# A change to a kernel

A Trainium2 kernel in Tile. Each change is traced through the code before it is run; then its result is given, and at the end why.

## The inputs

From the reference program:

~~~python
D_MODEL = 1024
BATCH = 1
SEQ = 512
DEPTH = 2
GRID_W = 64
CTX_LEN = 256
HEAD_DIM = 64
N_HEADS_A = 8
N_KV_A = 2
N_HEADS_B = 8
N_HEADS_C = 8
N_KV_C = 2
MIX_WIDTH = HEAD_DIM * (N_HEADS_A + N_HEADS_B + N_HEADS_C)
Q_BLOCK = 128
NB_ROWS = 8
NB_COLS = 16
WINDOW = 128
ROPE_THETA = 10000.0
EPS = 1e-6
IN_SIZES = (
    N_HEADS_A * HEAD_DIM, N_KV_A * HEAD_DIM, N_KV_A * HEAD_DIM,
    N_HEADS_B * HEAD_DIM, N_HEADS_B * HEAD_DIM, N_HEADS_B * HEAD_DIM,
    N_HEADS_C * HEAD_DIM, N_KV_C * HEAD_DIM, N_KV_C * HEAD_DIM,
    MIX_WIDTH,
)
IN_WIDTH = sum(IN_SIZES)
kernel_name = "hybrid_parallel_groups_flow_backbone"
_drawn_inputs = setup_inputs
def setup_inputs(seed: int = 0) -> dict:
    key = jax.random.key(seed)
    ks = jax.random.split(key, 14)
    f32 = jnp.float32
    n_rel = (2 * NB_ROWS - 1, 2 * NB_COLS - 1)
    return {
        "x": jax.random.normal(ks[0], (BATCH, SEQ, D_MODEL), f32),
        "c": jax.random.normal(ks[1], (BATCH, D_MODEL), f32),
        "ctx": jax.random.normal(ks[2], (BATCH, CTX_LEN, D_MODEL), f32),
        "c_ctx": jax.random.normal(ks[3], (D_MODEL,), f32),
        "norm_w": 1.0 + 0.05 * jax.random.normal(ks[4], (DEPTH, D_MODEL), f32),
        "ada_w": jax.random.normal(ks[5], (DEPTH, D_MODEL, 3 * D_MODEL), f32) * D_MODEL ** -0.5,
        "ada_b": 0.02 * jax.random.normal(ks[6], (DEPTH, 3 * D_MODEL), f32),
        "w_in": jax.random.normal(ks[7], (DEPTH, D_MODEL, IN_WIDTH), f32) * D_MODEL ** -0.5,
        "w_out": jax.random.normal(ks[8], (DEPTH, MIX_WIDTH, D_MODEL), f32) * MIX_WIDTH ** -0.5,
        "q_norm_a": 1.0 + 0.05 * jax.random.normal(ks[9], (DEPTH, HEAD_DIM), f32),
        "k_norm_a": 1.0 + 0.05 * jax.random.normal(ks[10], (DEPTH, HEAD_DIM), f32),
        "rpb_b": 0.1 * jax.random.normal(ks[11], (DEPTH, N_HEADS_B) + n_rel, f32),
        "sink_c": 0.5 * jax.random.normal(ks[12], (DEPTH, N_HEADS_C), f32),
        "final_norm_w": 1.0 + 0.05 * jax.random.normal(ks[13], (D_MODEL,), f32),
    }
def setup_inputs(seed=0):
    import zlib
    import numpy as np
    out = dict(_drawn_inputs(seed))
    spreads = {}
    factors = {'norm_w': 2.723,
     'ada_b': 2.702,
     'q_norm_a': 8.0,
     'k_norm_a': 8.0,
     'rpb_b': 8.0,
     'sink_c': 64.0}
    for name, (base, spread) in spreads.items():
        noise = np.random.default_rng([zlib.crc32(name.encode()), seed]).standard_normal(out[name].shape)
        drawn = base * np.exp(spread * noise) if base else spread * noise
        out[name] = __import__('jax').numpy.asarray(drawn.astype(out[name].dtype))
    for name, factor in factors.items():
        out[name] = (out[name] * factor).astype(out[name].dtype)
    return out
~~~

## The kernel

This version passes the check below. Parts that the changes do not touch are left out, as marked.

~~~python
from contextlib import ExitStack
import numpy as np
import concourse.bacc as bacc
import concourse.bass as bass
import concourse.tile as tile
from concourse import mybir
from concourse.bass_utils import run_bass_kernel_spmd
from concourse.masks import make_identity
F32 = mybir.dt.float32
F32R = mybir.dt.float32r
BF16 = mybir.dt.bfloat16
AF = mybir.ActivationFunctionType
OP = mybir.AluOpType
AX = mybir.AxisListType
PSUM = bass.MemoryType.PSUM
D = 1024
KT = 8
NT = 512
NCX = 256
NA = NT + NCX
HD = 64
FT = 12
EPS = 1e-6
NEG = -1.0e30
RPB = 8 * 15 * 31
RPAD = 32
FT_ORDER = (4, 5, 6, 7, 0, 8, 1, 9, 2, 10, 3, 11)
PLAN = [(None, [("g", 0), ("b", 0), ("v", 0)], (0, 18)),
# ... lines 29 to 39 left out
KEEP = 3
LATER = (5, 6, 7)
AT_ONCE = (2, 3)
RSPAN = 7 * 31 + 48
CFG = dict(lead=6.0, hp=600, hpf=600, pj=2, T=2, O=1, P=5, qt=5, kt=4, vt=4, gt=3, wh=5, ws=3, pt=3, bm=2, tA=1, OT=1, u=1, tl=1, ab="pj", tR=1, map={}, ada=2, h0=300, h1=1000, a0=9, H=2, hr=0, cp="A", cv="A", w0="D", w1="D", w2=(("D", "D"), ("D", "D")), hb="D", ws_="P")
WT_A_KV, WT_A, WT_BV, WT_BG = 0, 1, 5, 7
WF_BQ, WF_BK, WF_CQ, WF_CK, WF_CV, WF_CG = 0, 4, 8, 12, 13, 14
SM_C, SM_NW, SM_AB, SM_FW = 0, 16, 32, 80
SM_N = 88
BC_QN, BC_KN, BC_SINK = 0, 128, 256
BC_N = 272
EN = dict(qdk="D", q0="D", q1="P", q2="P", q3="P", cqlo="P", cklo="P", ckcp="D", cr0="P", cr1="P", cr2="P", sq="D", spl="DP", fin="P", tab="P")
def body(tc, xT, small, bcast, rpb, adaw, adat, wt, wf, wo, trigA, trigC, mskB, mskC, outT):
    nc = tc.nc
    es = ExitStack()
    const = es.enter_context(tc.tile_pool(name="const", bufs=1))
    wpool = es.enter_context(tc.tile_pool(name="w", bufs=CFG["wh"]))
    hpool = es.enter_context(tc.tile_pool(name="h", bufs=16))
    qkv = es.enter_context(tc.tile_pool(name="qkv", bufs=1))
    dram = es.enter_context(tc.tile_pool(name="dram", bufs=1, space=bass.MemoryType.DRAM))
    ps = es.enter_context(tc.tile_pool(name="ps", bufs=1, space=PSUM))
    ident = const.tile([128, 128], F32)
    make_identity(nc, ident)
    identr = const.tile([128, 128], F32R)
    nc.vector.tensor_copy(identr, ident)
    sm = const.tile([128, SM_N], F32)
    nc.sync.dma_start(sm, small)
    bc = const.tile([128, BC_N], F32)
    nc.sync.dma_start(bc, bass.AP(tensor=bcast.tensor, offset=bcast.offset, ap=[[0, 128], [1, BC_N]]))
    ones = const.tile([128, 2], F32)
    nc.vector.memset(ones, 1.0)
    mhalf = const.tile([128, 8], F32)
    nc.vector.memset(mhalf, -0.5)
    onesw = const.tile([128, 64], F32)
    nc.vector.memset(onesw, 1.0)
    negsink = const.tile([128, 16], F32)
    nc.vector.tensor_scalar(negsink, bc[:, BC_SINK:BC_SINK + 16], -1.0, None, op0=OP.mult)
    def pj():
        return ps.tile([128, 512], F32, name="pj", bufs=CFG["pj"])
    Sbig = ps.tile([128, 1536], F32)
    def psT():
        return ps.tile([128, 512], F32, name="T", bufs=CFG["T"])
    def after(inst, name):
        tc.add_manual_dep(inst.ins, name, mybir.DependencyInfo(mybir.DependencyClass.NoSync,
                                                               mybir.DependencyReason.DATA), reason="bank")
    Obig = ps.tile([128, 512], F32)
    opv = {"half": 0}
    def psO():
        return Obig
    def half_O():
        opv["half"] ^= 1
        return Obig[:, 256 * opv["half"]:256 * opv["half"] + 256]
    silu_c = const.tile([128, KT, 2], F32)
    th_c = const.tile([128, KT, 2], F32)
# ... lines 94 to 97 left out
    modT = {(l, t): const.tile([128, KT, 2], F32, name=f"mod{l}_{t}") for l in range(2) for t in range(3)}
    ADA = [((0, 1, j), (0, 0, j)) for j in range(KT)]
    ADA += [((l, t, j), (l, t, j + 1)) for l, t in ((0, 2), (1, 1)) for j in range(0, KT, 2)]
    DOT_AT = {(1, 0): 0, (1, 2): 8}
    spread = dram.tile([128, 2 * D], F32, name="spread")
    def spread_silu(i, pool):
        T = psT()
        for k in range(4):
            nc.tensor.transpose(T[:, k * 128:(k + 1) * 128],
                                silu_c[:, 4 * (i % 2) + k, i // 2:i // 2 + 1].to_broadcast([128, 128]), ident)
        sb = pool.tile([128, 512], F32, name="spr", bufs=2)
        nc.scalar.activation(sb, T, AF.Copy)
        nc.sync.dma_start(spread[:, i * 512:(i + 1) * 512], sb)
    def aside(to, src):
        i = nc.sync.dma_start(to, src)
        if pace["sp"]:
            after(i, pace["sp"])
    def dot(l, third, j, s, half, w, row, pool):
        m = modT[l, third][:, j, s:s + 1]
        n = row.shape[-1]
        junk = pool.tile([128, n], BF16, name=f"junk{n}", tag="adasb" if pool is wpool else f"junk{n}", bufs=1)
        c = SM_AB + l * 24 + third * 8 + j
        return nc.vector.tensor_tensor_reduce(out=junk, in0=w, in1=row, op0=OP.mult, op1=OP.add, scale=1.0,
                                              scalar=m if half else sm[:, c:c + 1], accum_out=m)
    class Dots:
        def __init__(self):
            self.jobs = [(h, j) for h in range(2) for j in range(KT)]
            self.n = self.at = self.wait = 0
            self.room = [qkv.tile([128, 3, 512], F32, name="dots", tag="vt", bufs=CFG["vt"]) for _ in range(2)]
            self.rows(0)
            for _ in range(3):
                self.load()
        def load(self):
            if self.n < len(self.jobs):
                half, j = self.jobs[self.n]
                aside(self.slot(self.n), adat[DOT_AT[1, 2] + j, :, half * 512:half * 512 + 512])
                self.n += 1
        def rows(self, half):
            aside(self.room[0][:, 0], spread[:, half * 512:half * 512 + 512])
        def slot(self, n):
            n %= 4
            return self.room[n > 0][:, n - 1 if n else 2]
# ... lines 140 to 152 left out
    def ada_load(k, pool, tag, bufs):
        sts = []
        for half in range(2):
            st = pool.tile([128, 4, 256], F32, name="ada", tag=tag, bufs=bufs)
            nc.sync.dma_start(st, adaw[k, half])
            sts.append(st)
        return sts
    def ada(k, sts, bank):
# ... lines 161 to 170 left out
        sb = wpool.tile([128, 256], F32, name="adasb", bufs=1)
# ... lines 172 to 186 left out
    abw = const.tile([128, 2, 2, KT], F32)
# ... lines 188 to 194 left out
    def split(src, shape, room=None):
        hi, lo = room or [wpool.tile([128, 512], F32R, name=n) for n in ("wh", "wl")]
        nc.scalar.activation(hi, src, AF.Copy)
        wlo["n"] += 1
        eng = nc.vector if wlo["by"][wlo["n"] % len(wlo["by"])] == "D" else nc.gpsimd
        eng.tensor_sub(lo, src, hi.bitcast(F32))
        a, b = shape
        return hi.rearrange("p (a b) -> p a b", a=a), lo.rearrange("p (a b) -> p a b", a=a)
    def load_w1(dram_ap, i, shape):
        st = wpool.tile([128, 512], F32, name="ws", bufs=CFG["ws"])
        pace["sp"] = nc.sync.dma_start(st, dram_ap[:, i * 512:(i + 1) * 512]).ins.name
        return split(st, shape)
    def load_w(dram_ap, shape):
        return [load_w1(dram_ap, i, shape) for i in range(2)]
    def load_wf(l, s):
        return load_w(wf[l, s], (4, 128))
    def load_wt(l, s):
        return load_w(wt[l, s, 0], (2, 256)) + load_w(wt[l, s, 1], (2, 256))
    hh, hl = {}, {}
    turn = {}
    def en(kind):
        turn[kind] = turn.get(kind, -1) + 1
        return nc.vector if EN[kind][turn[kind] % len(EN[kind])] == "D" else nc.gpsimd
    def cols(h, c0, n):
        return h[0][:, c0:c0 + n] if c0 < NT else h[1][:, c0 - NT:c0 - NT + n]
    def new_hL():
        t = hpool.tile([128, 64 + NT], F32R, name="hL")
        return t[:, 64:64 + NT], t
    def new_h():
        lat, wide = new_hL()
        return [lat, hpool.tile([128, NCX], F32R, name="hC"), wide]
    def wrap_h(kt):
        for h in (hh, hl):
            t = h[kt][2]
            nc.scalar.activation(t[:, 0:64], t[:, NT:NT + 64].bitcast(F32), AF.Copy)
    def paced(mm, i):
        if i % 3 == 0 and pace["at"]:
            after(mm, pace["at"])
    def off_tile(h, t):
        return h[2][:, t * 128:t * 128 + 128] if t < 4 else cols(h, t * 128, 128)
# ... lines 235 to 237 left out
        for c0, n in ((0, NT), (NT, NCX)):
# ... lines 239 to 253 left out
    behind = {}
    def proj_t(l, s, tiles, bank, done, tok=None):
        tok = tok or (lambda h, t: cols(h, t * 128, 128))
        banks = early.pop(("t", s), None)
# ... lines 258 to 272 left out
    def add_sq(sums, x, kt, n, pool, bank=psO):
        sq = pool.tile([128, NT], F32, name="sq", bufs=3)
# ... lines 275 to 285 left out
    def rstd_rows(pss, n, pool, out):
        k = n // 128
        rstd = pool.tile([128, 4], F32, name="rstd", bufs=3)
        i = nc.vector.tensor_scalar(rstd[:, 0:k], pss[:, 0:2 * k].rearrange("p (t s) -> p t s", s=2)[:, :, 0],
                                    1.0 / D, EPS, op0=OP.mult, op1=OP.add)
        behind["rstd"] = i.ins.name
        i = nc.gpsimd.tensor_tensor(rstd[:, 0:k], rstd[:, 0:k], mhalf[:, 0:k], op=OP.pow)
        behind["pow"] = i.ins.name
        if out is None:
            return rstd
        rstd_across(rstd, n, out)
        return out
    def rstd_across(rstd, n, out):
        return [nc.tensor.transpose(out[:, t * 128:(t + 1) * 128], rstd[:, t:t + 1].to_broadcast([128, 128]), ident)
                for t in range(n // 128)]
    xsrc = {0: [xT[kt * 128:(kt + 1) * 128, :] for kt in range(KT)]}
    SETS = ((0, NT), (NT, NA))
    with tc.tile_pool(name="p0", bufs=1, reuse_waits="tile") as p0:
        xs = {}
        rb = {}
        def load_x(s):
            c0, c1 = SETS[s]
            for kt in range(KT):
                x = p0.tile([128, c1 - c0], F32, name=f"x{s}", bufs=8)
                nc.sync.dma_start(x, xT[kt * 128:(kt + 1) * 128, c0:c1])
                xs[s, kt] = x
        def norm_x(s):
            n = SETS[s][1] - SETS[s][0]
            sums = []
            for kt in range(KT):
                add_sq(sums, xs[s, kt], kt, n, p0, lambda: Obig[:, s * 8:])
            r = p0.tile([128, n], F32, name=f"rb{s}")
            nc.scalar.activation(r, rstd_rows(sums[1], n, p0, Sbig[:, s * 512:s * 512 + n])[:, 0:n], AF.Copy)
            rb[s] = r
        def make_h(kt, s):
            A, B = [modT[0, t][:, kt, s:s + 1] for t in (1, 0)]
            n = SETS[s][1] - SETS[s][0]
            x = xs[s, kt]
            nc.vector.scalar_tensor_tensor(x, x, A, rb[s], op0=OP.mult, op1=OP.mult)
            nc.scalar.activation(hh[kt][s], x, AF.Identity, bias=B)
            if kt % 2 == s:
                nc.vector.scalar_tensor_tensor(hl[kt][s], x, B, hh[kt][s].bitcast(F32), op0=OP.add, op1=OP.subtract)
            else:
                nc.gpsimd.tensor_scalar(x, x, B, None, op0=OP.add)
                nc.gpsimd.tensor_sub(hl[kt][s], x, hh[kt][s].bitcast(F32))
# ... lines 331 to 339 left out
        def part(key, out, a, b, kt, i):
            begin = kt == 0 and key not in opened
            mm = nc.tensor.matmul(out, a, b, start=begin, stop=(kt == KT - 1 and i == 2), skip_group_check=True)
            if begin:
                opened[key] = mm
            elif kt == 0:
                after(mm, opened[key].ins.name)
# ... lines 347 to 374 left out
    def newQ():
        return qkv.tile([128, NA], F32R, name="qt", bufs=CFG["qt"])
    def newK():
        return qkv.tile([128, 2, NA], F32R, name="kt", bufs=CFG["kt"])
    def newV():
        return qkv.tile([128, 6, 2, 2, 64], F32R, name="vt", bufs=CFG["vt"])
    def new_u(j):
        if j in (7, 8):
            t = newK()
            return [[(0, t[:, x])] for x in range(2)]
        if j == 9:
            t = qkv.tile([128, 2, NA], F32R, name="ut", tag="vt", bufs=CFG["vt"])
            return [[(0, t[:, x])] for x in range(2)]
        if j == 10:
            return [[(0, newQ())] for x in range(2)]
        return [[(0, a), (NT, b)] for a, b, _ in (new_h(), new_h())]
    def split_u(t, uf, n, k, end=False):
        for (c0, hi), (_, lo) in zip(*t):
            c1 = min(n, c0 + hi.shape[-1])
            if c0 < n:
                nc.scalar.activation(hi[:, 0:c1 - c0], uf[:, c0:c1], AF.Copy)
                (nc.vector if end else en("spl")).tensor_sub(lo[:, 0:c1 - c0], uf[:, c0:c1], hi[:, 0:c1 - c0].bitcast(F32))
    def reload(l, j, pool):
        n = NT if l else NA
        ft = FT_ORDER[j]
        uf = pool.tile([128, NA], F32, name="uf", tag="gt", bufs=CFG["gt"])
        t = new_u(j)
        nc.sync.dma_start(uf[:, 0:n], udram[l, ft][:, 0:n])
        split_u(t, uf, n, j)
        ua[0][ft], ua[1][ft] = t
    def ucols(t, c0, n):
        b, tile_ = [x for x in t if x[0] <= c0][-1]
        return tile_[:, c0 - b:c0 - b + n]
    def load_wo(l, d, room=None):
        w = {}
        for i in (1, 0, 2):
            st = wpool.tile([128, 512], F32, name="ws", bufs=CFG["ws"])
            pace["sp"] = nc.sync.dma_start(st, wo[l, d, i]).ins.name
            w[i] = split(st, (4, 128), room and room())
        return w
    def out_mm(p, w, ft, c0, n, behind_mm=None):
        wh, wl = w[ft // 4]
        r = ft % 4
        for i, (a, b) in enumerate(((wh, 0), (wh, 1), (wl, 0))):
            mm = nc.tensor.matmul(p[:, 0:n], a[:, r, :], ucols(ua[b][ft], c0, n),
                                  start=(ft == FT_ORDER[0] and i == 0), stop=(ft == FT_ORDER[-1] and i == 2))
            if i == 0 and (behind_mm or pace["at"]):
                after(mm, behind_mm or pace["at"])
# ... lines 423 to 437 left out
    for l in range(2):
        last = l == 1
        with tc.tile_pool(name=f"p1_{l}", bufs=1, reuse_waits="tile") as p1:
            mixers(tc, nc, l, last, p1, ps, const, dict(locals()))
        with tc.tile_pool(name=f"p2_{l}", bufs=1, reuse_waits="tile") as p2:
            gate = modT[l, 2]
            banks = {"n": 0}
            def out_bank():
                banks["n"] += 1
                return out_banks[(banks["n"] + 1) % len(out_banks)]()
            def kept():
                t = p2.tile([128, 2, 512], F32R, name="kept", tag="room", bufs=3 * len(LATER))
                return t[:, 0], t[:, 1]
            def block(d, s, xs, sums, w):
                c0, c1 = SETS[s]
                n = c1 - c0
                xr = p2.tile([128, NT], F32, name="xr", bufs=3)
# ... lines 455 to 463 left out
                x = p2.tile([128, n], F32, name=f"xn{s}", bufs=8)
# ... lines 465 to 467 left out
                if s == 0:
                    xd = dram.tile([128, NT], F32, name=f"x1_{d}")
# ... lines 470 to 473 left out
            def normed(kt, s, y, rb, behind=None):
# ... lines 475 to 481 left out
                for h in (hh, hl):
                    if s:
                        h[kt][1] = hpool.tile([128, n], F32R, name="hC")
                    else:
                        h[kt][0], h[kt][2] = new_hL()
                B = modT[1, 0][:, kt, s:s + 1]
# ... lines 488 to 491 left out
            def scale_out(X, out, fw, c0, n, rb, k):
                e = nc.scalar if c0 else nc.sync
                keep = p2.tile([128, n], F32, name="rbl", bufs=2)
# ... lines 495 to 507 left out
            def finish_result():
                X = p2.tile([128, KT, NT], F32, name="X")
                sums = None
                for d in range(KT):
                    xr = p2.tile([128, NT], F32, name="xr", bufs=3)
# ... lines 513 to 526 left out
                    sq = p2.tile([128, NT], F32, name="sq", bufs=3)
# ... lines 528 to 548 left out
                for g_i, (c0, n, bank, b2) in enumerate(parts):
# ... lines 550 to 557 left out
                    sq = p2.tile([128, n], F32, name=f"sqp{g_i}")
# ... lines 559 to 576 left out
            def dot_begin():
                for s in range(2):
                    rows.append(p2.tile([128, D], F32, name="row", tag="room", bufs=3 * len(LATER)))
                    aside(rows[s], spread[:, s * D:(s + 1) * D])
                dot_load(0)
                dot_load(1)
            def dot_load(j):
                if j < KT:
                    dw[j] = p2.tile([128, D], F32, name="dw", tag="room", bufs=3 * len(LATER))
                    aside(dw[j], adat[DOT_AT[1, 0] + j])
            def dot_step(j):
                if j < KT:
                    for s in range(2):
                        dot(1, 0, j, s, 0, dw[j], rows[s], p2)
                    dot_load(j + 2)
            dn = {"n": 0}
            def dot_next():
                dot_step(dn["n"])
                dn["n"] += 1
            def factors(s):
                n = SETS[s][1] - SETS[s][0]
                rb = rstd_rows(sums[s][1], n, p2, psT())
                if s == 0:
                    keep = p2.tile([128, NT], F32, name="rbl")
                    nc.scalar.activation(keep, rb, AF.Copy)
                    rb = keep
                made[s] = [(xs[s][d], rb) for d in range(KT)]
            held = {}
            ws_ = {}
            def load_next(d):
                if d < KT and d not in heads:
                    ws_[d] = load_wo(l, d, kept if d in LATER else None)
            n_dots = {(2, 0): 1, (2, 1): 1, (3, 0): 1, (3, 1): 2, (4, 0): 3}
            def out_block(d, s, w):
                block(d, s, xs[s], sums[s], w)
                for _ in range(n_dots.get((d, s), 0)):
                    dot_next()
# ... lines 614 to 634 left out
def mixers(tc, nc, l, last, p1, ps, const, env):
# ... lines 636 to 644 left out
    def slot(name, dt=F32):
        tag = CFG["map"].get(name, name)
        return p1.tile([128, NA], dt, name=name, tag=tag, bufs=CFG[tag])
    newQ, newK, newV = [g_[k] for k in ("newQ", "newK", "newV")]
    def newG():
        return slot("gt")
    turns = {}
    def copy(out, src, kind):
        n = turns[kind] = turns.get(kind, -1) + 1
        if CFG[kind][n % len(CFG[kind])] == "A":
            nc.scalar.activation(out, src, AF.Copy)
        else:
            nc.vector.tensor_copy(out, src)
    tabs = {}
    def tables_a(l, j):
        base = slot("P").rearrange("p (c t f) -> p c t f", c=2, f=64)
        nc.sync.dma_start(base, trigA)
        nw = p1.tile([128, 64], F32, name="nw", bufs=1)
        off = (BC_QN, BC_KN)[j]
        nc.vector.tensor_scalar(nw, bc[:, off + l * 64:off + l * 64 + 64], 0.125 if j == 0 else 1.0, None,
                                op0=OP.mult)
        for c in range(2):
            t = tabs["qk"[j], c] = p1.tile([128, 6, 64], F32, name=f"tab{j}{c}", tag=f"tab{c}" if j else f"tabq{c}", bufs=1)
            en("tab").tensor_mul(t, base[:, c], nw[:, None, :].to_broadcast([128, 6, 64]))
    def rope_a(p, t2, j, e):
        src = p[:, :, 0:128].rearrange("p t (h f) -> p t h f", h=2)
        if e is nc.gpsimd:
            qs = p1.tile([128, 4, 64], F32, name="qs", bufs=2)
            nc.scalar.activation(qs.rearrange("p (t h) f -> p t h f", t=2), src, AF.Copy)
            src = qs.rearrange("p (t h) f -> p t h f", t=2)
        sq = p1.tile([128, 4, 64], F32, name="tA", bufs=CFG["tA"])
        t1 = p1.tile([128, 4, 64], F32, name="tC", bufs=1)
        t2_ = p1.tile([128, 4, 64], F32, name="tB", bufs=CFG["tA"])
# ... lines 678 to 685 left out
        ss = p1.tile([128, 4], F32, name="ssA", bufs=2)
# ... lines 687 to 693 left out
    def a_kv(bank):
        kd = [newK() for _ in range(2)]
        V = newV()
        def done(p, t2):
# ... lines 698 to 701 left out
            for t in range(2):
                qd = p1.tile([128, 2, 2, 2, 64], F32R, name="qd", bufs=2)
# ... lines 704 to 706 left out
                T = psT()
# ... lines 708 to 711 left out
                for h in range(2):
                    nc.scalar.activation(kd[h][:, :, (t2 + t) * 128:(t2 + t + 1) * 128],
                                         T[:, h * 256:(h + 1) * 256].rearrange("p (x c) -> p x c", x=2), AF.Copy)
        yield from proj_t(l, WT_A_KV, 6, bank, done)
        return kd, V
    def v_copy(V, src, t2):
        src = src.rearrange("p t (h f) -> p t h f", h=2)
        hi = V[:, t2:t2 + 2, :, 0, :]
        copy(hi, src, "cv")
        nc.vector.tensor_sub(V[:, t2:t2 + 2, :, 1, :], src, hi.bitcast(F32))
    def g_silu(G, p, t2, off=128):
        src = p[:, :, off:off + 128]
        th = p1.tile([128, 2, 128], F32, name="th", bufs=1)
        nc.scalar.activation(th, src, AF.Tanh, scale=0.5)
        nc.vector.scalar_tensor_tensor(G[:, t2 * 128:(t2 + 2) * 128].rearrange("p (t c) -> p t c", t=2), th, 1.0,
                                       src, op0=OP.add, op1=OP.mult)
    def a_pair(i, bank):
        Q = [newQ() for _ in range(2)]
        G = newG()
        def done(p, t2):
# ... lines 732 to 734 left out
            g_silu(G, p, t2)
            t1 = next(r)
            qd = p1.tile([128, 4, 128], F32R, name="qd", bufs=2)
            nc.scalar.activation(qd[:, :, 0:64], t1, AF.Copy)
            e.tensor_sub(qd[:, :, 64:128], t1, qd[:, :, 0:64].bitcast(F32))
            T = psT()
            for t in range(2):
                for h in range(2):
                    nc.tensor.transpose(T[:, (2 * h + t) * 128:(2 * h + t + 1) * 128].bitcast(F32R),
                                        qd[:, 2 * t + h], identr)
            for h in range(2):
                nc.scalar.activation(Q[h][:, t2 * 128:(t2 + 2) * 128], T[:, h * 256:(h + 1) * 256], AF.Copy)
        yield from proj_t(l, WT_A + i, nq, bank, done)
        return Q, G
    def b_qk(i, bank):
        Q = [newQ() for _ in range(2)]
        def done_q(p, c0, n):
            for h in range(2):
                o, x = 64 * h, 64 * (1 - h)
                nc.scalar.activation(Q[h][o:o + 64, c0:c0 + n], p[o:o + 64], AF.Copy, scale=0.125)
                nc.vector.scalar_tensor_tensor(Q[h][x:x + 64, c0:c0 + n], p[o:o + 64], 0.125,
                                               Q[h][o:o + 64, c0:c0 + n].bitcast(F32),
                                               op0=OP.mult, op1=OP.subtract)
        yield from proj_f(l, WF_BQ + i, need_cq, bank, done_q)
        K = [newK() for _ in range(2)]
        def done_k(p, c0, n):
            for h in range(2):
                o, x = 64 * h, 64 * (1 - h)
                k = K[h]
                nc.scalar.activation(k[o:o + 64, 0, c0:c0 + n], p[o:o + 64], AF.Copy)
                nc.vector.tensor_sub(k[o:o + 64, 1, c0:c0 + n], p[o:o + 64], k[o:o + 64, 0, c0:c0 + n].bitcast(F32))
                nc.vector.tensor_copy(k[x:x + 64, :, c0:c0 + n], k[o:o + 64, :, c0:c0 + n].bitcast(F32))
        yield from proj_f(l, WF_BK + i, True, bank, done_k)
        return Q, K
    def b_v(m, bank):
        V = [newV() for _ in range(2)]
        def done(p, t2):
            for x in range(2):
                v_copy(V[x], p[:, :, x * 128:x * 128 + 128], t2)
        yield from proj_t(l, WT_BV + m, 6, bank, done, g_["off_tile"])
        return V
    def b_g(m, bank):
        G = [newG() for _ in range(2)]
        def done(p, t2):
            for x in range(2):
                g_silu(G[x], p, t2, x * 128)
        yield from proj_t(l, WT_BG + m, nq, bank, done)
        return G
    def tables_c():
        for c in range(2):
            t = p1.tile([128, NT], F32, name=f"tabx{c}", tag=f"tab{c}", bufs=1)
            nc.sync.dma_start(t, trigC[c])
            tabs["C", c] = t
    def rowmajor(ap):
        return ap.rearrange("p (r c) -> p c r", r=8)
    def colmajor(ap):
        return ap.rearrange("p (c r) -> p c r", r=8)
    def rope_c(s, scale, need_ctx, bank):
        q = p1.tile([128, NT], F32, name="tA", bufs=CFG["tA"])
        r = slot("tR")
        def done(p, c0, n):
            if c0:
                nc.scalar.activation(r[:, NT:NA], p, AF.Copy, scale=scale)
            else:
                nc.scalar.activation(rowmajor(q), colmajor(p), AF.Copy, scale=scale)
        yield from proj_f(l, s, need_ctx, bank, done)
        sw = p1.tile([128, NT], F32, name="tB", bufs=CFG["tA"])
# ... lines 802 to 807 left out
    def c_q(i, bank):
        r = yield from rope_c(WF_CQ + i, 0.125, need_cq, bank)
        Q = [newQ() for _ in range(2)]
        for h in range(2):
            o, x = 64 * h, 64 * (1 - h)
            nc.scalar.activation(Q[h][o:o + 64, 0:ncol], r[o:o + 64, 0:ncol], AF.Copy)
            en("cqlo").tensor_sub(Q[h][x:x + 64, 0:ncol], r[o:o + 64, 0:ncol], Q[h][o:o + 64, 0:ncol].bitcast(F32))
        return Q
    def c_kv(bank):
        r = yield from rope_c(WF_CK, 1.0, True, bank)
        K = [newK() for _ in range(2)]
# ... lines 819 to 825 left out
        def done(p, c0, n):
            if c0:
                nc.scalar.activation(v[:, NT:NA], p, AF.Copy)
            else:
                nc.scalar.activation(rowmajor(v[:, 0:NT]), colmajor(p), AF.Copy)
        yield from proj_f(l, WF_CV, True, bank, done)
        V = newV()
        for t2 in range(0, 6, 2):
            T = psT()
# ... lines 835 to 838 left out
    def c_g(i, bank):
        G = p1.tile([128, NA], F32, name="gc", tag="bm", bufs=CFG["bm"])
        def done(p, c0, n):
            th = p1.tile([128, NT], F32, name="th", bufs=1)
            nc.scalar.activation(th[:, 0:n], p, AF.Tanh, scale=0.5)
            nc.vector.scalar_tensor_tensor(G[:, c0:c0 + n], th[:, 0:n], 1.0, p, op0=OP.add, op1=OP.mult)
        yield from proj_f(l, WF_CG + i, need_cq, bank, done)
        return G
    def c_pair(i, bank):
        Q = yield from c_q(i, bank)
        G = yield from c_g(i, bank)
        return Q, G
    def newP():
        return slot("P")
    def pt_copy(T, n):
        hi = p1.tile([128, 512], F32R, name="pth", bufs=CFG["pt"])
        lo = p1.tile([128, 512], F32R, name="ptl", bufs=CFG["pt"])
        copy(hi[:, 0:n], T[:, 0:n], "cp")
        i = nc.vector.tensor_sub(lo[:, 0:n], T[:, 0:n], hi[:, 0:n].bitcast(F32))
        pace["dve"] = i.ins.name
        return hi, lo
    def mul(*args, **kw):
        m = nc.tensor.matmul(*args, **kw)
        pace["pe"] = m.ins.name
        return m
    def turn(*args, **kw):
        m = nc.tensor.transpose(*args, **kw)
        pace["pe"] = m.ins.name
        return m
    def pv(O, v, pt, o, c0, n, first, final):
        for x in range(2):
            a = mul(O if c0 is None else O[:, c0:c0 + n], v, pt[x][:, o:o + n], start=first and x == 0,
                                 stop=final and x == 1, skip_group_check=True)
            if first and x == 0 and "last" in opv:
                after(a, opv["last"])
            if final and x == 1:
                opv["last"] = a.ins.name
    def o_out(O, OT, h, c0, n):
        tmp = p1.tile([64, 512], F32, name="otmp", bufs=1)
        nc.scalar.activation(tmp[:, 0:n], O[64:128, 0:n], AF.Copy)
        nc.vector.tensor_add(OT[64 * h:64 * h + 64, c0:c0 + n], O[0:64, 0:n], tmp[:, 0:n])
    third = {"n": 2}
    def sbank():
        k = third["n"] = (third["n"] + 1) % 3
        return Sbig[:, k * 512:(k + 1) * 512]
    class Unit:
        def __init__(self, c, h, K, v, sink=None, bm=None, tiles=()):
            self.c, self.h, self.Q, self.K, self.v, self.sink, self.bm, self.tiles = \
                c, h, c["Q"][h], K, v, sink, bm, tiles
        def stat(self, name, i, n=1):
            if name not in self.c:
                self.c[name] = p1.tile([128, 12], F32, name=name, bufs=2)
            return self.c[name][:, self.h * 6 + i:self.h * 6 + i + n]
        def OT(self):
            if "OT" not in self.c:
                self.c["OT"] = slot("OT")
            return self.c["OT"]
    def ahead(steps):
        late = None
        for turns, sums, t in steps:
            pt = turns()
            yield t
            if late:
                late[0](late[1])
                yield late[2]
            late = sums, pt, t
        late[0](late[1])
        yield late[2]
    class CtxUnit(Unit):
        def scores(self):
            S = Sbig[:, 0:512]
            for t in range(2):
                for x in range(2):
                    mul(S[:, t * 256:(t + 1) * 256], self.Q[:, NT + t * 128:NT + (t + 1) * 128],
                                     self.K[:, x, NT:NA], start=(t == 0 and x == 0), stop=(x == 1),
                                     skip_group_check=True)
            nm = self.stat("negm", 4, 2)
            nc.vector.tensor_reduce(nm, S[:, 0:512].rearrange("p (t c) -> p t c", t=2), axis=AX.X, op=OP.max,
                                    negate=True)
            if self.sink is not None:
                nc.vector.tensor_scalar(nm, nm, self.sink, None, op0=OP.min)
            self.P = newP()
            for t in range(2):
                nc.scalar.activation(self.P[:, t * 256:(t + 1) * 256], S[:, t * 256:(t + 1) * 256], AF.Exp,
                                     bias=self.stat("negm", 4 + t), accum_out=self.stat("sums", 4 + t))
            yield 0.45
        def values(self):
            T = psT()
            for kb in range(2):
                for t in range(2):
                    turn(T[:, (2 * kb + t) * 128:(2 * kb + t + 1) * 128],
                                        self.P[:, t * 256 + kb * 128:t * 256 + (kb + 1) * 128], ident)
            pt = pt_copy(T, 512)
            yield 0.45
            O = half_O()
            for kb in range(2):
                pv(O, self.v(4 + kb), pt, kb * 256, 0, 256, kb == 0, kb == 1)
            o_out(O, self.OT(), self.h, NT, NCX)
            yield 0.45
    class GlobalUnit(Unit):
        def scores(self):
            self.P = []
            for i in self.tiles:
                cx, loc = ((512, 0), (768, 1024))[i % 2]
                for c0, c1, o in ((NT, NA, cx), (0, NT, loc)):
                    for x in range(2):
                        mul(Sbig[:, o:o + c1 - c0], self.Q[:, i * 128:(i + 1) * 128],
                                         self.K[:, x, c0:c1], start=(x == 0), stop=(x == 1), skip_group_check=True)
                yield 0.65
            for i in self.tiles:
                S = Sbig[:, 768 * (i % 2):768 * (i % 2) + 768]
                nm = self.stat("negm", i)
                nc.vector.tensor_reduce(nm, S, axis=AX.X, op=OP.max, negate=True)
                P = newP()
                nc.scalar.activation(P, S, AF.Exp, bias=nm, accum_out=self.stat("sums", i))
                self.P.append(P)
                yield 0
        def values(self):
            O = half_O()
            def turns(k2):
                T = psT()
                for k in range(2):
                    for j in range(2):
                        o = ((k2 + k + 2) % 6 if j else k2 + k) * 128
                        turn(T[:, (2 * k + j) * 128:(2 * k + j + 1) * 128], self.P[j][:, o:o + 128], ident)
                return pt_copy(T, 512)
            def sums(k2, pt):
                for k in range(2):
                    pv(O, self.v(k2 + k), pt, k * 256, 0, 256, k2 + k == 0, k2 + k == 5)
            yield from ahead([(lambda k2=k2: turns(k2), lambda pt, k2=k2: sums(k2, pt), 0.45) for k2 in range(0, 6, 2)])
            o_out(O, self.OT(), self.h, self.tiles[0] * 128, 256)
    KS = [(0, 1), (0, 1, 2), (1, 2, 3), (2, 3)]
    class BandUnit(Unit):
        def scores(self):
            self.P, self.pos = {}, {}
            place = {1: (128, 128, 512), 2: (768, 1024, 768), 0: (0, 0, 256), 3: (1024, 1280, 1024)}
            for pair in ((1, 2), (0, 3)):
                for i in pair:
                    ks = KS[i]
                    nl = 128 * len(ks)
                    s0, loc, cx = place[i]
                    q = self.Q[:, i * 128:(i + 1) * 128]
                    for x in range(2):
                        mul(Sbig[:, cx:cx + 256], q, self.K[:, x, NT:NA],
                                         start=(x == 0), stop=(x == 1), skip_group_check=True)
                        mul(Sbig[:, loc:loc + nl], q, self.K[:, x, ks[0] * 128:ks[0] * 128 + nl],
                                         start=(x == 0 and nl > 256), stop=(x == 1), skip_group_check=True)
                    yield (nl + 256) * 2 / 2400
                for i in pair:
                    ks = KS[i]
                    s0, loc, cx = place[i]
                    n = 128 * len(ks) + 256
                    nm = self.stat("negm", i)
                    P = newP()
                    nc.vector.tensor_tensor_reduce(out=P[:, 0:n], in0=Sbig[:, s0:s0 + n], in1=self.bm()(i),
                                                   op0=OP.add, op1=OP.min, scale=-1.0,
                                                   scalar=self.sink if self.sink is not None else 3.0e38, accum_out=nm)
                    nc.scalar.activation(P[:, 0:n], P[:, 0:n], AF.Exp, bias=nm, scale=-1.0,
                                         accum_out=self.stat("sums", i))
                    self.P[i] = P
                    d = {kb: loc - s0 + 128 * j for j, kb in enumerate(ks)}
                    d[4], d[5] = cx - s0, cx - s0 + 128
                    self.pos[i] = d
                    yield 0
        def values(self):
            O = psO()
            for n, kb in enumerate((4, 5, 0, 1, 2, 3)):
                qs = [i for i in range(4) if kb in self.pos[i]]
                T = psT()
                for j, i in enumerate(qs):
                    o = self.pos[i][kb]
                    turn(T[:, j * 128:(j + 1) * 128], self.P[i][:, o:o + 128], ident)
                k = len(qs) * 128
                pt = pt_copy(T, k)
                yield k / 1200
                pv(O, self.v(kb), pt, 0, qs[0] * 128, k, n == 0, n == 5)
                yield k / 1200
            o_out(O, self.OT(), self.h, 0, NT)
    class NearUnit(Unit):
        PLAN = {1: (64, 0, 0, 256, {1: 0, 2: 128, 4: 256, 5: 384}),
# ... lines 1019 to 1021 left out
        def scores(self):
            self.P = {}
            for i in (1, 2, 0, 3):
                k0, p0, loc, cx, _ = self.PLAN[i]
                nl = min(256, NT - k0, 128 * i + 192)
                S = sbank()
                q = self.Q[:, i * 128:(i + 1) * 128]
                for x in range(2):
                    a = mul(S[:, cx:cx + 256], q, self.K[:, x, NT:NA], start=(x == 0), stop=(x == 1),
                                         skip_group_check=True)
                    b = mul(S[:, loc:loc + nl], q, self.K[:, x, k0:k0 + nl], start=False,
                                         stop=(x == 1), skip_group_check=True)
                    if x == 0:
                        after(b, a.ins.name)
                yield (nl + 256) * 2 / 2400
                n = nl + 256
                nm = self.stat("negm", i)
                P = newP()
                if n < 512:
                    z = 0 if p0 else n
                    nc.gpsimd.memset(P[:, z:z + 64], 0.0)
                nc.vector.tensor_tensor_reduce(out=P[:, p0:p0 + n], in0=S[:, 0:n], in1=self.bm()(i), op0=OP.add,
                                               op1=OP.min, scale=-1.0, scalar=3.0e38, accum_out=nm)
                nc.scalar.activation(P[:, p0:p0 + n], P[:, p0:p0 + n], AF.Exp, bias=nm, scale=-1.0,
                                     accum_out=self.stat("sums", i))
                self.P[i] = P
                yield 0
        def values(self):
            O = psO()
            for n, kb in enumerate((4, 5, 1, 2, 3, 0)):
                qs = [i for i in range(4) if kb in self.PLAN[i][4]]
                T = psT()
                for j, i in enumerate(qs):
                    o = self.PLAN[i][4][kb]
                    turn(T[:, j * 128:(j + 1) * 128], self.P[i][:, o:o + 128], ident)
                k = len(qs) * 128
                pt = pt_copy(T, k)
                yield k / 1200
                out = O[:, qs[0] * 128:qs[0] * 128 + k] if kb else O.rearrange("p (t c) -> p t c", t=4)[:, 0:4:3]
                pv(out, self.v(kb), pt, 0, None, k, n == 0, n == 5)
                yield k / 1200
            o_out(O, self.OT(), self.h, 0, NT)
    def units(kind, i, Q, K, V, G, extra):
        c = dict(kind=kind, i=i, Q=Q, G=G)
        out = []
        for h in range(2):
            if kind == "B":
                vh, k, sink = h, K[h], None
                box = []
                def bm(h=h, box=box):
                    if not box:
                        box.append(extra(2 * i + h))
                    return box[0]
            else:
                vh = i // 2
                k = K[vh]
                j = l * 8 + 2 * i + h
                sink = negsink[:, j:j + 1] if kind == "C" else None
                bm = (lambda: extra)
            v = lambda kb, vh=vh: V[:, kb, vh].rearrange("p x f -> p (x f)")
            if kind == "A":
                out += [GlobalUnit(c, h, k, v, tiles=t) for t in ((0, 1), (2, 3))]
            else:
                out.append((NearUnit if kind == "B" else BandUnit)(c, h, k, v, sink, bm))
            if not last:
                out.append(CtxUnit(c, h, k, v, sink))
        return c, out
    def finish(c, end=False):
        kind, i, G, OT, sums, negm = [c[k] for k in ("kind", "i", "G", "OT", "sums", "negm")]
        if callable(G):
            G = G()
        if kind == "C":
            ex = p1.tile([128, 12], F32, name="ex", bufs=2)
            for h in range(2):
                j = BC_SINK + l * 8 + 2 * i + h
                nc.scalar.activation(ex[:, h * 6:h * 6 + nq], negm[:, h * 6:h * 6 + nq], AF.Exp, bias=bc[:, j:j + 1])
                nc.vector.tensor_add(sums[:, h * 6:h * 6 + nq], sums[:, h * 6:h * 6 + nq], ex[:, h * 6:h * 6 + nq])
        rec = p1.tile([128, 2, 6], F32, name="rec", bufs=2)
        nc.vector.reciprocal(rec[:, :, 0:nq], sums.rearrange("p (h t) -> p h t", h=2)[:, :, 0:nq])
        if kind == "C":
            R = slot("tR")
        else:
            R = G
        R = R.rearrange("p (t h f) -> p t h f", h=2, f=64)
        u = slot("u")
        ft = {"A": 0, "B": 4, "C": 8}[kind] + i
        if end:
            nc.vector.tensor_copy(R[:, 0:nq], rec[:, :, 0:nq].rearrange("p h t -> p t h")[:, :, :, None]
# ... lines 1110 to 1114 left out
        for c0, n in ((0, 4), (4, nq - 4)):
            if not n:
                continue
            T = psT()
# ... lines 1119 to 1136 left out
        else:
            d = dram.tile([128, NA], F32, name=f"u{l}_{ft}")
# ... lines 1139 to 1141 left out
    def chain(gens):
        for g in gens:
            yield from g
    def attend(pair):
        if pair is not None:
            c, us = pair
            for n, un in enumerate(us):
                sc = un.scores()
                yield from zipped(chain(pend), sc)
                pend.clear()
                pend.append(un.values())
            pend.append(finish(c, c["kind"] == "C" and c["i"] == 3))
# ... lines 1154 to 1196 left out
    def bias_b():
        def make(h):
            w = p1.tile([128, RSPAN], F32, name="wr", bufs=1)
# ... lines 1200 to 1202 left out
            BM = p1.tile([128, 1152], F32, name="bm", bufs=CFG["bm"])
            nc.sync.dma_start(BM, mskB)
            def fill(o, n, col):
                src = bass.AP(tensor=w.tensor, offset=w.offset + 264 - col, ap=[w.ap[0], [-1, n // 8], [-31, 8]])
                b = BM[:, o:o + n].rearrange("p (c r) -> p c r", r=8)
                nc.gpsimd.tensor_add(b, src, b)
# ... lines 1209 to 1211 left out
            def bm(i):
                return BM[:, (0, 448, 448, 704)[i]:(448, 960, 960, 1152)[i]]
            return bm
        return make
    def bias_c():
        m = p1.tile([128, 896], F32, name="msk", tag="bm", bufs=CFG["bm"])
        nc.sync.dma_start(m, mskC)
        def bm(i):
            return m[:, (384, 256, 0, 0)[i]:(896, 896, 640, 512)[i]]
        return bm
    ada_jobs = list(range(KT, len(ADA))) if l == 0 else []
    ada_next = []
    def ada_pre():
        if ada_jobs:
            job = ada_jobs.pop(0)
            ada_next.append((job, ada_load(job, g_["qkv"], "vt", CFG["vt"])))
    dots = []
    def one_piece():
        if last:
            if not dots:
                dots.append(g_["Dots"]())
            dots[0].step()
        elif ada_next:
            job, sts = ada_next.pop(0)
            ada(job, sts, pj)
            ada_pre()
# ... lines 1238 to 1253 left out
    TA = {"A": 16.5, "B": 12.5, "C": 12.5, None: 1.0}
    TC = 0.0 if last else 2.7
# ... lines 1256 to 1260 left out
    def any_bank():
        k = free["n"]
        free["n"] = (k + 1) % (7 if last else 4)
        return psT() if k < 2 else pj() if k < 4 else Sbig[:, (k - 4) * 512:(k - 3) * 512]
# ... lines 1265 to 1269 left out
    def work(items, bank):
        for k, i in items:
            made[k, i] = yield from make[k](i, bank)
# ... lines 1273 to 1275 left out
    for pair, items, n_ada in PLAN:
        if pair is None and not last:
            items = items[1:] + items[:1]
        if pair is not None:
            kind, i = pair
            if kind == "B":
                Q, K = made["b", i]
                prev = units("B", i, Q, K, made["v", i // 2][i % 2], lambda i=i: made["g", i // 2][i % 2], bmb)
            else:
                Q, G = made[kind.lower(), i]
                K, V = made[kind.lower() + "kv", 0]
# ... lines 1287 to 1297 left out
    Q, G = made["c", 3]
    K, V = made["ckv", 0]
    prev = units("C", 3, Q, K, V, G, bmc)
    def rest():
        yield from attend(prev)
        yield from chain(pend)
    def urgent(gen):
        while True:
            with tc.high_priority(offset=CFG["hr"]):
                try:
                    x = next(gen)
                except StopIteration:
                    return
            yield x
# ... lines 1312 to 1329 left out
    def trig(rows, cols):
        ang = np.concatenate([rows[:, None].astype(f32) * freq, cols[:, None].astype(f32) * freq], -1).astype(f32)
        return np.cos(ang).astype(f32), np.sin(ang).astype(f32)
# ... lines 1333 to 1347 left out
    def mb(qt, k0, k1):
        qc = 16 * qt + p // 8
        cs = np.clip(qc - 8, 0, 48)
        kc = np.arange(k0, k1) // 8
        ok = (kc[None] >= cs[:, None]) & (kc[None] < cs[:, None] + 16)
        return np.where(ok, 0, NEG).astype(f32)
# ... lines 1354 to 1356 left out
def kernel(x, c, ctx, c_ctx, norm_w, ada_w, ada_b, w_in, w_out, q_norm_a, k_norm_a, rpb_b, sink_c, final_norm_w):
# ... lines 1358 to 1387 left out
    ins = dict(xT=xT, small=small, bcast=bcast, rpb=rpb, adaw=adaw, adat=adat, wt=wt, wf=wf, wo=wo, trigA=tA, trigC=tC,
               mskB=mB, mskC=mC)
    ins = {k: np.ascontiguousarray(v) for k, v in ins.items()}
    nc = bacc.Bacc("TRN2", target_bir_lowering=False, num_devices=1, dynamic_dma_scratch_size=256)
    aps = [nc.dram_tensor(f"{n}_dram", a.shape, mybir.dt.from_np(a.dtype), kind="ExternalInput").ap()
           for n, a in ins.items()]
    out = nc.dram_tensor("out_0_dram", (D, NT), F32, kind="ExternalOutput").ap()
# ... lines 1395 to 1400 left out
~~~

## The check

Each version is built for the chip and then run in the instruction-level simulator with its race detector on. The run must end, and the outputs must be finite and agree with the reference within bounds. A version can fail by a data race, a semaphore race, a deadlock, NaN or inf, wrong values, a read of memory that it has not written, or a refusal by the build. The simulator fills memory that was never written with NaN and refuses most reads of bytes that still belong to an earlier tile. Tile gives a tile its slot at its first write; tiles of one tag take their slots in the order in which the code first writes them, while other ready work may be reordered; a deadlock over slots is found when the kernel is built. The race detector takes semaphore waits and drains, with what follows from them, as order. Queue order serves between TensorE's matmuls and transposes, except in the row-tile case below; on another engine it does not order a compute instruction's write after an earlier compute instruction's read, whatever the distance. It also counts as data races, when nothing orders them, two engines on one PSUM bank and 32-partition quadrant, reads included; two matmuls from different row tiles of one tiling mode into one bank and quadrant; and two Pool instructions in which different Q7 cores both read or both write the same 16 partitions, the cores being counted from each operand's start partition. A wait on an engine's compute instruction covers its earlier compute instructions. Most reads of SBUF or PSUM bytes last written under another tensor's name are refused, padding included.

## Change 1, to the kernel above

~~~diff
--- before.py
+++ after.py
@@ -735,8 +735,11 @@
             g_silu(G, p, t2)
             t1 = next(r)
             qd = p1.tile([128, 4, 128], F32R, name="qd", bufs=2)
-            nc.scalar.activation(qd[:, :, 0:64], t1, AF.Copy)
-            e.tensor_sub(qd[:, :, 64:128], t1, qd[:, :, 0:64].bitcast(F32))
+            blocks = qd.rearrange("p a f -> p (a f)").rearrange("p (t b f) -> p t b f", t=2, b=4)
+            hi, lo = blocks[:, :, 0:4:3], blocks[:, :, 1:3]
+            src = t1.rearrange("p (t h) f -> p t h f", t=2)
+            nc.scalar.activation(hi, src, AF.Copy)
+            e.tensor_sub(lo, src, hi.bitcast(F32))
             T = psT()
             for t in range(2):
                 for h in range(2):
@@ -877,6 +880,12 @@
         tmp = p1.tile([64, 512], F32, name="otmp", bufs=1)
         nc.scalar.activation(tmp[:, 0:n], O[64:128, 0:n], AF.Copy)
         nc.vector.tensor_add(OT[64 * h:64 * h + 64, c0:c0 + n], O[0:64, 0:n], tmp[:, 0:n])
+    def o_both(O, OT, c0):
+        tmp = p1.tile([64, 512], F32, name="otmp", bufs=1)
+        nc.scalar.activation(tmp[:, 0:256], O[64:128, 0:256], AF.Copy)
+        for h in range(2):
+            nc.vector.tensor_add(OT[64 * h:64 * h + 64, c0:c0 + 128], O[0:64, h * 128:h * 128 + 128],
+                                 tmp[:, h * 128:h * 128 + 128])
     third = {"n": 2}
     def sbank():
         k = third["n"] = (third["n"] + 1) % 3
@@ -885,10 +894,11 @@
         def __init__(self, c, h, K, v, sink=None, bm=None, tiles=()):
             self.c, self.h, self.Q, self.K, self.v, self.sink, self.bm, self.tiles = \
                 c, h, c["Q"][h], K, v, sink, bm, tiles
-        def stat(self, name, i, n=1):
+        def stat(self, name, i, n=1, h=None):
             if name not in self.c:
                 self.c[name] = p1.tile([128, 12], F32, name=name, bufs=2)
-            return self.c[name][:, self.h * 6 + i:self.h * 6 + i + n]
+            a = (self.h if h is None else h) * 6 + i
+            return self.c[name][:, a:a + n]
         def OT(self):
             if "OT" not in self.c:
                 self.c["OT"] = slot("OT")
@@ -937,20 +947,33 @@
             yield 0.45
     class GlobalUnit(Unit):
         def scores(self):
+            i = self.tiles[0]
+            Q = [q[:, i * 128:(i + 1) * 128] for q in self.c["Q"]]
+            whole = []
+            for h, x, c0, c1, o in ((0, 0, NT, NA, 512), (0, 1, NT, NA, 512), (1, 0, NT, NA, 768), (0, 0, 0, NT, 0),
+                                    (1, 0, 0, NT, 1024)):
+                whole.append(mul(Sbig[:, o:o + c1 - c0], Q[h], self.K[:, x, c0:c1], start=(x == 0 and o != 768),
+                                 stop=False, skip_group_check=True))
+                if o == 768:
+                    after(whole[2], whole[0].ins.name)
+                yield (c1 - c0) / 2400
+            last = None
+            for h, c0, o in ((1, NT, 768), (0, 0, 0), (1, 0, 1024), (0, 256, 256), (1, 256, 1280)):
+                r = slice(64 * h, 64 * h + 64)
+                with tc.high_priority(offset=200):
+                    m = mul(Sbig[:, o:o + 256], Q[h][r], self.K[r, 1, c0:c0 + 256], start=False, stop=True,
+                            skip_group_check=True)
+                for w in whole[1:] if last is None else (last,):
+                    after(m, w.ins.name)
+                last = m
+            yield 0.33
             self.P = []
-            for i in self.tiles:
-                cx, loc = ((512, 0), (768, 1024))[i % 2]
-                for c0, c1, o in ((NT, NA, cx), (0, NT, loc)):
-                    for x in range(2):
-                        mul(Sbig[:, o:o + c1 - c0], self.Q[:, i * 128:(i + 1) * 128],
-                                         self.K[:, x, c0:c1], start=(x == 0), stop=(x == 1), skip_group_check=True)
-                yield 0.65
-            for i in self.tiles:
-                S = Sbig[:, 768 * (i % 2):768 * (i % 2) + 768]
-                nm = self.stat("negm", i)
+            for h in range(2):
+                S = Sbig[:, 768 * h:768 * h + 768]
+                nm = self.stat("negm", i, h=h)
                 nc.vector.tensor_reduce(nm, S, axis=AX.X, op=OP.max, negate=True)
                 P = newP()
-                nc.scalar.activation(P, S, AF.Exp, bias=nm, accum_out=self.stat("sums", i))
+                nc.scalar.activation(P, S, AF.Exp, bias=nm, accum_out=self.stat("sums", i, h=h))
                 self.P.append(P)
                 yield 0
         def values(self):
@@ -958,15 +981,15 @@
             def turns(k2):
                 T = psT()
                 for k in range(2):
-                    for j in range(2):
-                        o = ((k2 + k + 2) % 6 if j else k2 + k) * 128
-                        turn(T[:, (2 * k + j) * 128:(2 * k + j + 1) * 128], self.P[j][:, o:o + 128], ident)
+                    for h in range(2):
+                        o = ((k2 + k + 2) % 6 if h else k2 + k) * 128
+                        turn(T[:, (2 * k + h) * 128:(2 * k + h + 1) * 128], self.P[h][:, o:o + 128], ident)
                 return pt_copy(T, 512)
             def sums(k2, pt):
                 for k in range(2):
                     pv(O, self.v(k2 + k), pt, k * 256, 0, 256, k2 + k == 0, k2 + k == 5)
             yield from ahead([(lambda k2=k2: turns(k2), lambda pt, k2=k2: sums(k2, pt), 0.45) for k2 in range(0, 6, 2)])
-            o_out(O, self.OT(), self.h, self.tiles[0] * 128, 256)
+            o_both(O, self.OT(), self.tiles[0] * 128)
     KS = [(0, 1), (0, 1, 2), (1, 2, 3), (2, 3)]
     class BandUnit(Unit):
         def scores(self):
@@ -1064,6 +1087,9 @@
     def units(kind, i, Q, K, V, G, extra):
         c = dict(kind=kind, i=i, Q=Q, G=G)
         out = []
+        if kind == "A":
+            v = lambda kb: V[:, kb, i // 2].rearrange("p x f -> p (x f)")
+            out += [GlobalUnit(c, 0, K[i // 2], v, tiles=(t,)) for t in range(4)]
         for h in range(2):
             if kind == "B":
                 vh, k, sink = h, K[h], None
@@ -1079,9 +1105,7 @@
                 sink = negsink[:, j:j + 1] if kind == "C" else None
                 bm = (lambda: extra)
             v = lambda kb, vh=vh: V[:, kb, vh].rearrange("p x f -> p (x f)")
-            if kind == "A":
-                out += [GlobalUnit(c, h, k, v, tiles=t) for t in ((0, 1), (2, 3))]
-            else:
+            if kind != "A":
                 out.append((NearUnit if kind == "B" else BandUnit)(c, h, k, v, sink, bm))
             if not last:
                 out.append(CtxUnit(c, h, k, v, sink))
~~~

### Trace

1. The diff, hunk by hunk.
- a_pair.done: `qd` ([128, 4, 128] F32R, tag qd) is viewed as [t=2, b=4, 64]. `hi` goes to blocks 0 and 3, `lo` to blocks 1 and 2. ScalarE and `e` write them.
- `o_both`: new; ScalarE and VectorE read `Obig`, tile `otmp` [64, 512], writes `OT`.
- `stat`: gains an explicit `h`; columns h*6+i of `negm` and `sums`.
- GlobalUnit.scores: one query tile, both heads. Five 128-row matmuls, then five 64-row matmuls into `Sbig` (banks 0, 1, 2 at columns 0, 512, 1024), with NoSync `after` edges.
- values: `j` renamed `h`; `o_both` replaces `o_out`.
- units: four GlobalUnits per pair, built before the head loop.

2. Layout of `qd`. Flat index is t*256 + b*64. The transposes read `qd[:, 2 * t + h]`, 128 elements at t*256 + h*128. For h=0 these are blocks 0 and 1: hi of head 0, then lo of head 0. For h=1 they are blocks 2 and 3: `lo[..1]` = lo of head 1, then `hi[..1]` = hi of head 1. So Q[0] rows are [hi; lo] and Q[1] rows are [lo; hi]. All 512 elements are written before the transposes. `src` splits `t1` as (t h), the order that `2 * t + h` assumed before. Where `t1` is made is left out (rope_a).

3. Arithmetic of the scores. The old code multiplied Q = [hi; lo] by `K[:, x]` for x = 0, 1 over all 128 rows. That is the full product only if `K[:, x]` holds the same 64 features in both halves; the lines filling the key `qd` in a_kv are left out. With duplicated halves, [lo; hi] gives the same sum, so CtxUnit is unaffected. The new half matmuls use `r = slice(64 * h, 64 * h + 64)`: rows 0:64 of Q[0] (hi) and rows 64:128 of Q[1] (hi), against `K[r, 1]` (lo). Only lo·lo is dropped, a second-order term. Coverage: head 0 context has x=0 and x=1 whole; head 1 context has x=0 whole plus half (o=768); head 0 local has x=0 whole plus halves at 0 and 256; head 1 local has x=0 whole plus halves at 1024 and 1280. Every region gets hi·hi, lo·hi and hi·lo.

4. Written-bits. whole[0] (o=512, bank 1) has start and clears bank 1. whole[1] accumulates onto 512:768. whole[2] (o=768) has no start and sits after whole[0]; its bits are clear, so it overwrites. whole[3] starts bank 0 and whole[4] starts bank 2, each 512 columns. The first half matmul is placed after `whole[1:]`, which follow whole[0], and the rest chain through `last`. No start falls inside an open group. The Trainium skill, page "PSUM — Partial Sum Buffer", names this idiom (one start per bank and quadrant, disjoint columns) as working.

5. Row tiles and banks. The half matmuls in order:
- m1: h=1, rows 64:128, columns 768:1024, bank 1.
- m2: h=0, rows 0:64, columns 0:256, bank 0.
- m3: h=1, rows 64:128, columns 1024:1280, bank 2.
- m4: h=0, rows 0:64, columns 256:512, bank 0.
- m5: h=1, rows 64:128, columns 1280:1536, bank 2.
Do two different row tiles of the 64-row mode meet in one bank? Within a unit, bank 0 sees only rows 0:64, and banks 1 and 2 see only rows 64:128. Head 0's context term in bank 1 is kept as the whole 128-row whole[1], which avoids such a pair. The next unit repeats the same map of tile to bank. No other printed matmul into `Sbig` slices its rows. The same PSUM page warns that different row tiles must not share a bank at once; the map respects that.

6. Mixed modes in one bank. m1 accumulates in bank 1 onto whole[2]'s columns with queue order only; m2 does so onto whole[3], m3 onto whole[4]. These pairs are a 128-row matmul and a 64-row matmul, so they belong to two tiling modes. The check counts pairs "of one tiling mode". Its other sentence excepts "the row-tile case below" from queue order, and m1 with whole[2] starts at row 64 against row 0, with overlapping rows. The Trainium skill, page "TensorE: Matmul & The Clock Gate", states that matmuls start and end in program order, and that weight loads overlap only where row groups differ. The rows here overlap, which supports queue order. This is the thinnest closure.

7. Operand legality. `Q[h][r]` and `self.K[r, 1, ...]` start on the same partition, 0 or 64. The output starts at partition 0, has 128 partitions and 256 fp32 columns, and lies inside one bank. Both operands are F32R. The Trainium skill does not say that float32r excludes row tiles; a refusal there stays a residual risk. `hi` and `lo` have three free dims; rope_a already issues such patterns, and the steps are 256, 192 or 64, and 1 elements, all inside the partition row.

8. Readers of `Sbig`. Head 0 reads 0:768 (banks 0 and 1) and head 1 reads 768:1536 (banks 1 and 2). VectorE's reduce of head 1 and ScalarE's Exp of head 0 share bank 1. `Sbig` is a single tile, and Tile serializes two engines on one bank within a tensor. The same tracking holds the next unit's whole[0] behind both Exp reads. All 1536 columns are written before the reads (step 3).

9. values. Head 0's P is [local 512 | context 256], so block kb is at kb*128. Head 1's P is [context | local]: kb=0 gives 256, kb=3 gives 640, kb=4 gives 0, kb=5 gives 128, matching `(k2 + k + 2) % 6`. T columns are (2k+h)*128, and `pv` takes `k * 256` with width 256, so O columns 0:128 are head 0 and 128:256 are head 1. Both heads use `V[:, kb, i // 2]`, as the old `vh = i // 2` did. The lambda `v` closes over `i` and `V`, which are fixed within the call, and is passed by value before `v` is rebound.

10. `o_both`. `tmp[:, 0:256]` is written before both adds. Head h goes to `OT[64h:64h+64, c0:c0+128]`, with c0 = 0, 128, 256, 384. Each add has one PSUM input and one SBUF input, both from partition 0. With the CtxUnits writing NT:NA, `OT` is fully covered. `negm` and `sums` get columns 0 to 3 and 6 to 9 from the GlobalUnits, and 4, 5, 10, 11 from the CtxUnits.

11. Slots. Each GlobalUnit takes two P tiles. While one unit's values run, the next unit's scores add two more: four of `P=5`, as before. Both Q tiles of the pair live until the last unit, as Q[1] did; Q[0] now lives longer (to unit 4 in the last layer, unit 5 otherwise). With qt=5, the current pair and the next pair need four. Any fifth depends on PLAN and weave, which are left out. The `after` edges all point backwards in program order and form no cycle. The local name `last` in scores shadows the outer one only there, and it is assigned before use.

12. Weighing. No fault is certain on the printed lines. The riskiest new access is m1's accumulation into bank 1 from rows 64:128. It is closed by the tuple `(0, 1, NT, NA, 512)`, which keeps head 0's bank-1 term whole, and by `after(m, w.ins.name)`. Residual risks, in order: the detector treating whole-against-half pairs as unordered, a build refusal of the float32r row tile, and a slot deadlock on qt. The forecast is a pass.

Verdict before the run: it passes the check (chance of passing: 70 in 100).

### Result

The version passed the check. It also gave the right result on a Trainium2 chip.

## Why change 1 passed

A near version failed with a data race:

~~~text
PsumBankConflict: PSUM bank conflict (core 0): PE WRITE(Sbig_91) and the earlier PE WRITE(Sbig_91) both use PSUM bank 1, partitions 0-31, and nothing orders them: the earlier instruction is PE instruction #1861 and engine PE is only synchronized with PE instructions through #1840. PSUM collision: two Tensor Engine matmuls from different row tiles (stationary operands at SBUF partitions 64 and 0, tiling mode 64x128) write the same PSUM bank quadrant (partitions 0-127 and 0-127) without ordering. The PE array runs different row tiles of one tiling mode concurrently; on trn2 this is NRT error 1004 (PSUM_COLLISION) at 4 or more fp32 columns per matmul and silently wrong sums at 1-2 columns.
[cut]
~~~

From that version to this one:

~~~diff
--- before.py
+++ after.py
@@ -950,19 +950,19 @@
             i = self.tiles[0]
             Q = [q[:, i * 128:(i + 1) * 128] for q in self.c["Q"]]
-            places = ((0, 0, NT, 0), (0, NT, NA, 512), (1, NT, NA, 768), (1, 0, NT, 1024))
             whole = []
-            for h, c0, c1, o in places:
-                whole.append(mul(Sbig[:, o:o + c1 - c0], Q[h], self.K[:, 0, c0:c1], start=(o != 768), stop=False,
-                                 skip_group_check=True))
+            for h, x, c0, c1, o in ((0, 0, NT, NA, 512), (0, 1, NT, NA, 512), (1, 0, NT, NA, 768), (0, 0, 0, NT, 0),
+                                    (1, 0, 0, NT, 1024)):
+                whole.append(mul(Sbig[:, o:o + c1 - c0], Q[h], self.K[:, x, c0:c1], start=(x == 0 and o != 768),
+                                 stop=False, skip_group_check=True))
                 if o == 768:
-                    after(whole[2], whole[1].ins.name)
+                    after(whole[2], whole[0].ins.name)
                 yield (c1 - c0) / 2400
             last = None
-            for h, c0, o in ((0, 0, 0), (1, NT, 768), (0, 256, 256), (1, 0, 1024), (0, NT, 512), (1, 256, 1280)):
+            for h, c0, o in ((1, NT, 768), (0, 0, 0), (1, 0, 1024), (0, 256, 256), (1, 256, 1280)):
                 r = slice(64 * h, 64 * h + 64)
                 with tc.high_priority(offset=200):
                     m = mul(Sbig[:, o:o + 256], Q[h][r], self.K[r, 1, c0:c0 + 256], start=False, stop=True,
                             skip_group_check=True)
-                for w in whole[2:] if last is None else (last,):
+                for w in whole[1:] if last is None else (last,):
                     after(m, w.ins.name)
                 last = m
~~~

The weak place is bank 1 of `Sbig` (columns 512:1024), which holds the context scores of both heads. The rule comes from the message, and the Trainium skill, page "PSUM — Partial Sum Buffer", agrees: two matmuls from different row tiles of one tiling mode must not write one bank and quadrant on queue order alone.

The near version issued six 64-row matmuls. `(1, NT, 768)` reads rows 64:128 and `(0, NT, 512)` reads rows 0:64, and both write bank 1. This is the pair in the message, which names bank 1, stationary partitions 64 and 0, and mode 64x128; no other bank receives both tiles, and the version without `(0, NT, 512)` passes. The `after(m, w.ins.name)` chain is NoSync. It fixes issue order and adds no semaphore wait. At 256 fp32 columns, message and page both give error 1004 on the chip (not run).

This version removes `(0, NT, 512)` and computes that term as the 128-row `(0, 1, NT, NA, 512)`. `(1, NT, 768)` remains and is safe because it is the only 64-row writer of bank 1. Of the 64-row matmuls, bank 0 gets only rows 0:64, from `(0, 0, 0)` and `(0, 256, 256)`, and bank 2 gets only rows 64:128, from `(1, 0, 1024)` and `(1, 256, 1280)`. The kernel before the change used all 128 rows in these matmuls.

The trace in hindsight. Step 5 decided it: it mapped the five 64-row matmuls to banks and saw that whole[1] keeps rows 0:64 out of bank 1. One clause is false: step 11 says that both Q tiles live until the last unit, but in layer 0 `Q[0]` is last read by unit 5 of six, as the parenthesis in that step says. The verdict does not rest on it.

The check settles that the detector accepts 128-row against 64-row writes in one bank (step 6), that the build accepts float32r row tiles (step 7), and that `qt` does not deadlock (step 11). For the chip, only its own right result speaks.

Step 2 rested on the left-out order of `t1`, step 3 on the left-out filling of the key `qd`, and step 11 on PLAN and weave. In step 4, "which follow whole[0]" has no printed edge for whole[3] and whole[4]; whole[1] and whole[2] suffice.

To carry over. When a change slices matmul operands to 64 rows, list each such matmul with its start partition and its PSUM bank, and check that no bank and quadrant receives two row tiles of one tiling mode without a semaphore wait or an explicit drain. A NoSync ordering edge does not count as that wait.
